# A change to a kernel

A Trainium2 kernel in raw Bass. Each change is traced through the code before it is run; then its result is given, and at the end why.

## The inputs

From the reference program:

~~~python
D_MODEL = 1024
BATCH = 1
SEQ = 512
DEPTH = 2
CHUNK = 64
REC_CHUNK = 16
Q_BLOCK = 128
N_MEM = 256
EPS = 1e-6
MASK_VALUE = -1e30
LB_FLOOR = 1e-30
MLA_HEADS = 4
MLA_Q_LORA = 256
MLA_KV_LORA = 256
MLA_NOPE = 128
MLA_ROPE = 64
MLA_V = 128
MLA_QK = MLA_NOPE + MLA_ROPE
ROPE_THETA = 10000.0
GLA_HEADS = 4
GLA_DK = 32
GLA_DV = 64
GLA_GATE_RANK = 16
GLA_TAU = 16.0
HGRN_HEADS = 4
HGRN_DK = 64
HGRN_DV = 64
D_MIX = MLA_HEADS * MLA_V + GLA_HEADS * GLA_DV + HGRN_HEADS * HGRN_DV
IN_SIZES = (
    MLA_Q_LORA, MLA_KV_LORA, MLA_ROPE,
    GLA_HEADS * GLA_DK, GLA_HEADS * GLA_DK, GLA_HEADS * GLA_DV,
    GLA_GATE_RANK, GLA_HEADS * GLA_DV,
    HGRN_HEADS * HGRN_DK, HGRN_HEADS * HGRN_DK,
    HGRN_HEADS * HGRN_DV, HGRN_HEADS * HGRN_DV,
)
P_IN = sum(IN_SIZES)
CA_HEADS = 4
CA_HEAD_DIM = 128
D_FF = 2816
CONV_WIDTH = 3
kernel_name = 'hybrid_mla_gla_hgrn2_memory_convglu'
~~~

The reference program's inputs, by name, type and shape:

~~~text
x: float32 [1, 512, 1024]
mem: float32 [1, 256, 1024]
positions: int32 [1, 512]
norm_mix: float32 [2, 1024]
w_in: float32 [2, 1024, 2384]
mla_q_lat_norm: float32 [2, 256]
w_q_up: float32 [2, 256, 768]
mla_kv_lat_norm: float32 [2, 256]
w_kv_up: float32 [2, 256, 1024]
mla_q_norm: float32 [2, 192]
mla_k_norm: float32 [2, 192]
gla_w_gate: float32 [2, 16, 128]
gla_b_gate: float32 [2, 128]
gla_out_norm: float32 [2, 64]
hgrn_lb_logits: float32 [2, 256]
hgrn_out_norm: float32 [2, 64]
w_mix_out: float32 [2, 1024, 1024]
norm_ca: float32 [2, 1024]
norm_mem: float32 [2, 1024]
w_ca_q: float32 [2, 1024, 512]
w_ca_kv: float32 [2, 1024, 1024]
ca_q_norm: float32 [2, 128]
ca_k_norm: float32 [2, 128]
w_ca_out: float32 [2, 512, 1024]
norm_ffn: float32 [2, 1024]
w_ffn_in: float32 [2, 1024, 5632]
ffn_conv_w: float32 [2, 3, 2816]
ffn_conv_b: float32 [2, 2816]
w_ffn_out: float32 [2, 2816, 1024]
~~~

## The kernel

This version passes the check below. Parts that the changes do not touch are left out, as marked.

~~~python
def build_trunk(nc, A, out):
    import concourse.bass as bass
    from concourse import mybir
    from contextlib import ExitStack
    import math
    import numpy as np
    f32, f32r, bf16 = mybir.dt.float32, mybir.dt.float32r, mybir.dt.bfloat16
    i32, u8 = mybir.dt.int32, mybir.dt.uint8
    ACT, ALU, AX = mybir.ActivationFunctionType, mybir.AluOpType, mybir.AxisListType
    P = 128
    DEPTH, D, P_IN = A["w_in"].shape
    SEQ = A["x"].shape[1]
    NM = A["mem"].shape[1]
    NT, KD, MT = SEQ // P, D // P, NM // P
    QL, KVL = A["w_q_up"].shape[1], A["w_kv_up"].shape[1]
    NH = 4
    NOPE = VD = P
    QK = A["w_q_up"].shape[2] // NH
    ROPE = QK - NOPE
    GDK, GDV = A["gla_w_gate"].shape[2] // NH, A["gla_out_norm"].shape[1]
    RANK = A["gla_w_gate"].shape[1]
# ... lines 22 to 40 left out
    ROPE_LR = ROPE + RANK
    rows_of, at = {}, 0
# ... lines 43 to 45 left out
        rows_of[name] = (at, n)
        at += n
    ROWS = at
# ... lines 49 to 54 left out
    slabs, slab_at = [], {}
    def slab(name, nk, cols, src):
        slab_at[name] = len(slabs)
# ... lines 58 to 107 left out
    def half_of(name, w, nk_all, half, k0=0):
        for n in range((nk_all + 1) // 2):
            nk = min(2, nk_all - 2 * n)
            slab((name, half, n), nk, HALF, cut(w, k0 + 2 * n, nk, half * HALF, HALF))
    for half in range(2):
# ... lines 113 to 127 left out
    for half in range(2):
# ... lines 129 to 133 left out
        for half in range(2):
            half_of(("ffo", g), A["w_ffn_out"], FCG, half, k0=g * FCG)
    NS = len(slabs)
    RAW, SPLIT, SLAB = 3, 3, 1024
    with ExitStack() as ctx:
# ... lines 139 to 144 left out
        ident = sb("ident", [P, P])
        ones = sb("ones", [P, P])
        LEVELS = (1, 2, 4, 8, 16, 32, 64)
# ... lines 148 to 159 left out
        w_gate = sb("w_gate", [ROPE_LR, NH * GDK])
# ... lines 161 to 164 left out
        gate_tmp = sb("gate_tmp", [P, SEQ])
# ... lines 166 to 169 left out
        base = nc.sbuf_base - ARENA
        def place(name, kb, shape, dt=f32):
            size = 4 * int(np.prod(shape[1:]))
            assert int(kb * KB) + size <= ARENA, name
            return nc.alloc_sbuf_tensor_at(name, shape, dt, offset=base + int(kb * KB))
        x_hi = place("x_hi", 0, [P, KD, SEQ], f32r)
        x_lo = place("x_lo", 16, [P, KD, SEQ], f32r)
        scores_h = place("scores_h", 24, [P, NT, NH, P])
        R0, R1, R2, R3, R4, R5 = 32, 48, 72, 80, 104, 125
# ... lines 179 to 185 left out
        lat = place("lat", R1, [P, 4, SEQ])
# ... lines 187 to 192 left out
        q_sq = place("q_sq", R1, [P, NT, NH * QK])
        k_sq = place("k_sq", R0 + 8, [P, NT, NH * NOPE])
        ya_hi, ya_lo = place("ya_hi", R3 + 4, [P, NH, SEQ], f32r), place("ya_lo", R3 + 12, [P, NH, SEQ], f32r)
        yb_hi, yb_lo = place("yb_hi", R1 + 8, [P, NH, SEQ], f32r), place("yb_lo", R1 + 16, [P, NH, SEQ], f32r)
# ... lines 197 to 199 left out
        o_tok = place("o_tok", R1, [P, NT, 512])
        k_hat = place("k_hat", R1 + 8, [P, 3, NT, P])
        state = place("state", R1 + 14, [P, NT - 1, 512])
        o_sq = place("o_sq", R1 + 20, [P, 2, 512])
        Q, K = place("Q", R4, [P, 3, SEQ]), place("K", R4 + 6, [P, 3, SEQ])
        decay = place("decay", R4 + 12, [P, 3, SEQ])
        decay_m = place("decay_m", R4 + 18, [P, 3, SEQ // 2])
        rope_lr = place("rope_lr", R4 + 18, [ROPE_LR, SEQ])
        bv_tok = place("bv_tok", R5, [P, NT, NH * GDV])
# ... lines 209 to 215 stand in the diff
        cq_tok = place("cq_tok", R3 + 8, [P, NT, NH * P])
        cqT = place("cqT", R3 + 16, [P, NH, SEQ])
        cq_sq = place("cq_sq", R4, [P, NT, NH * P])
        cprobsT = [place(f"cprobsT{i}", R4 + 8 + 10 * i, [P, MT, SEQ]) for i in range(2)]
# ... lines 220 to 222 left out
        gate_in = [place(f"gate_in{i}", 76 + 2.25 * i, [P, CONV - 1 + SEQ]) for i in range(2)]
        conv = [place(f"conv{i}", 81 + 2 * i, [P, SEQ]) for i in range(2)]
        conv_silu = [place(f"conv_silu{i}", 85 + 2 * i, [P, SEQ]) for i in range(2)]
# ... lines 226 to 232 stand in the diff
        pos_i = place("pos_i", R4 + 2, [P, NT], i32)
        pos_f = place("pos_f", R4 + 3, [P, NT])
        ang = place("ang", R4 + 4, [P, NT, ROPE // 2])
        turns_i = place("turns_i", R4 + 5, [P, NT, ROPE // 2], i32)
        turns = place("turns", R4 + 6, [P, NT, ROPE // 2])
        over = place("over", R4 + 7, [P, NT, ROPE // 2])
        freq = place("freq", R4 + 8, [P, ROPE // 2])
        pairs = place("pairs", R4 + 9, [P, len(LEVELS), P // 2])
        pb = [ctx.enter_context(nc.psum_tensor(f"bank{i}", [P, 512], f32)) for i in range(8)]
        names = """lo_split hi_split slab_used spread_in mem_in rows_t gains_ready chain_v chain_a chain_p
            hT_mm h_in h_sq_done h_sq_sum r_cols_mm hk_mm hk_evac x_hi_done x_lo_done r_done r_diag_done r_mm r_bc_done
            lat_mm lat_evac lat_sq_done lat_sq_sum lat_hi_done lat_lo_done lat_ss_mm r_lat_done
            rope_mm rope_lr_done rope_t rope_evac q_mm q_evac k_mm k_evac v_mm v_evac qk_ss qk_r qk_done qkT_mm qkT_evac
            feat_mm feat_evac f_sig q_silu tok_mm tok_evac gate_mm gate_exp gate_min gate_done
            score_mm score_max score_exp probs_done probsT_mm probsT_evac pv_mm pv_hi pv_lo
            qk_prod diag_mm diag_evac decays_done scores_base q_level k_level sweep_mm swept khat_t khat_evac u_mm state_done o_mm o_sq_done o_evac o_ss o_r o_done yT_mm yT_hi yT_lo
            proj_mm h_added mem_r memT_mm m_hi_done m_lo_done ckv_mm ckv_evac ck_ss ck_r ck_done ckT_mm ckT_evac
# ... lines 250 to 252 left out
        S = {n: ctx.enter_context(nc.semaphore(n)) for n in names}
# ... lines 254 to 256 left out
        def gain_of(layer, name, n):
            c = rows_of[name][0] + n
            return gains_all[:, layer, c:c + 1]
# ... lines 260 to 268 left out
            def link(ins):
                count[0] += 1
                ins.then_inc(sem, 1)
                eng.wait_ge(sem, count[0])
# ... lines 273 to 296 left out
        PER_LAYER = dict(
# ... lines 298 to 300 left out
            gate_mm=1, diag_mm=1, score_mm=20, probsT_mm=20, pv_mm=2 * NH, sweep_mm=4 * len(LEVELS), khat_t=3, u_mm=NT - 1,
# ... lines 302 to 311 left out
        def past(layer, name):
            return layer * PER_LAYER[name]
        with nc.Block() as block:
            arrivals, total = [], [0] * RAW
            @block.sync
            def _(sp):
                def x_tile(t):
                    sp.dma_start(x_tok[:, t, :], A["x"][0, t * P:(t + 1) * P, :]).then_inc(x_in[t], 16)
                def small_rows():
                    for name, (r0, n) in rows_of.items():
# ... lines 322 to 326 left out
                        sp.dma_start(rows[r0 - KD:r0 - KD + n, :, :], src).then_inc(S["rows_in"], 16)
# ... lines 328 to 332 left out
                for layer in range(DEPTH):
                    for i, (nk, cols, src) in enumerate(slabs):
                        gi = layer * NS + i
                        if i == slab_at["q_up", 0]:
                            sp.dma_start(w_gate[ROPE:ROPE_LR, :], A["gla_w_gate"][layer]).then_inc(S["spread_in"], 16)
# ... lines 338 to 340 left out
                        if i == slab_at["mix", 1, 0]:
# ... lines 342 to 345 left out
                            for m in range(MT):
                                sp.dma_start(mem_tok[:, m, :], A["mem"][0, m * P:(m + 1) * P, :]).then_inc(S["mem_in"], 16)
# ... lines 348 to 356 left out
                for half in range(2):
                    for t in range(NT):
                        sp.wait_ge(S["h_added"], DEPTH * PER_LAYER["h_added"] - NT * (2 - half) + t + 1)
# ... lines 360 to 459 left out
            released = {}
            freed, count = {}, {}
            @block.tensor
            def _(pe):
                def turn_rows(src, n):
                    for l in range(DEPTH):
                        mm = pe.transpose(pb[6][:, l * P:l * P + n], src[0:n, l, :], ident[0:n, 0:n])
                    mm.then_inc(S["rows_t"], 1)
                pe.wait_ge(S["identity_done"], 1)
                pe.wait_ge(S["logits_in"], 16)
                pe.transpose(pb[7][:, 0:2 * DEPTH], lb_rows[:, :], ident[0:2 * DEPTH, 0:2 * DEPTH]).then_inc(S["lbT"], 1)
                freed[7] = (S["bounds_done"], 1)
                freed[6] = (S["gains_ready"], 1)
                for layer in range(DEPTH):
                    def mark(ins, sem):
                        ins.then_inc(sem, 1)
                        count[id(sem)] = count.get(id(sem), 0) + 1
                        return sem, count[id(sem)]
                    def claim(b):
                        if b in freed:
                            pe.wait_ge(*freed[b])
                    def use(name):
                        nk, cols, _ = slabs[slab_at[name]]
                        i = layer * NS + slab_at[name]
                        pe.wait_ge(S["lo_split"], i + 1)
                        return [w[i % SPLIT][:, 0:nk * cols].rearrange("p (k c) -> p k c", k=nk) for w in (w_hi, w_lo)]
                    def product(o, a, b, first, last):
                        (ah, al), (bh, bl) = a, b
                        pe.matmul(o, ah, bh, start=first, stop=False)
                        pe.matmul(o, ah, bl, start=False, stop=False)
                        return pe.matmul(o, al, bh, start=False, stop=last)
# ... lines 491 to 510 left out
                    def turn_x_first():
                        for t in range(NT):
                            turn_x(0, t, 7)
                        freed[7] = (S["h_in"], KD)
                    def spread_r(n):
                        claim(4)
                        if layer == 0 and n == 0:
                            pe.wait_ge(S["r_diag_done"], 1)
                            src = r_diag[:, :, :].rearrange("p t c -> p (t c)")
                        else:
                            pe.wait_ge(S["h_sq_sum"], past(layer, "h_sq_sum") + 2 * n)
                            src = h_sq[:, 0, :]
                        mark(pe.matmul(pb[4][:, :], ones[:, :], src, start=True, stop=True), S["r_mm"])
                        freed[4] = (S["r_bc_done"], past(layer, "r_bc_done") + n + 1)
                    def r_columns(n):
                        claim(6)
                        pe.wait_ge(S["h_sq_sum"], past(layer, "h_sq_sum") + n)
                        for t in range(NT):
                            mm = pe.matmul(pb[6][:, t:t + 1], h_sq[:, 0, t * P:(t + 1) * P], ones[:, 0:1], start=True, stop=True)
                        mark(mm, S["r_cols_mm"])
                        freed[6] = (S["r_done"], past(layer, "r_done") + n + 1)
                    def turn_back(ts):
                        for t in ts:
                            for half in range(2):
                                b = 4 + 2 * (t % 2) + half
                                claim(b)
                                for c in range(NT):
                                    mm = pe.transpose(pb[b][:, c * P:(c + 1) * P], h[:, half * NT + c, t * P:(t + 1) * P], ident[:, :])
                                mark(mm, S["hk_mm"])
                                freed[b] = (S["hk_evac"], 2 * t + half + 1)
                    def feature_chunk(name, b, w, done, evac, cols=P):
                        claim(b)
                        wh, wl = use(name)
                        for k in range(KD):
                            pe.wait_ge(S["x_lo_done"], past(layer, "x_lo_done") + w * KD + k + 1)
                            mm = product(pb[b][0:cols, :], (wh[:, k, :], wl[:, k, :]), (x_hi[:, k, :], x_lo[:, k, :]),
# ... lines 547 to 552 stand in the diff
                        for i, n in enumerate(names):
                            if i in before:
                                before[i]()
                            wh, wl = use(n)
                            for kk in range(slabs[slab_at[n]][0]):
                                if ready is not None:
                                    pe.wait_ge(*ready(k))
                                (xh, xl), kx = (x, k0 + k) if x2 is None or k < k2 else (x2, k - k2)
                                for t in range(nt):
                                    if k == 0 and not opened:
                                        claim(b0 + t)
                                    c = slice(t * P, (t + 1) * P)
                                    a, b = ((wh[:, kk, c], wl[:, kk, c]), (xh[:, kx, :], xl[:, kx, :])) if turned else \
                                        ((xh[:, kx, c], xl[:, kx, c]), (wh[:, kk, :], wl[:, kk, :]))
                                    mm = product(pb[b0 + t][:, 0:cols], a, b, k == 0 and not opened, k == nk_all - 1)
# ... lines 568 to 573 left out
                    def attend(base, banks, groups, score, n_keys, q_from, values, pT, pr, steps=None, between=lambda i: None):
# ... lines 575 to 577 left out
                        for i in steps or range(items + pv_after(base)):
# ... lines 579 to 589 left out
                            if 0 <= j < items:
# ... lines 591 to 593 left out
                                for c in range(0, sum(n_keys(t) for t in groups[j % n_groups]), P):
                                    mm = pe.transpose(pb[b][:, c:c + P], pr[j % FLIGHT][:, c:c + P], ident[:, :])
                                mark(mm, S["probsT_mm"])
                                freed[b] = (S["probsT_evac"], past(layer, "probsT_evac") + base + j + 1)
                            j = i - pv_after(base)
                            if 0 <= j < items and j % n_groups == n_groups - 1:
                                hd = j // n_groups
                                b = pv_banks[hd % len(pv_banks)]
                                claim(b)
# ... lines 603 to 607 left out
                                                   start=(n == 0), stop=(n == n_blocks - 1))
                                mark(mm, S["pv_mm"])
                                freed[b] = (S["pv_lo"], past(layer, "pv_lo") + base // MLA_ITEMS * NH + hd + 1)
# ... lines 611 to 631 stand in the diff
                    pe.wait_ge(S["lat_sq_sum"], past(layer, "lat_sq_sum") + 2)
                    for n in range(2):
                        for t in range(NT):
                            mm = pe.matmul(pb[1][:, n * NT + t:n * NT + t + 1], lat_sq[:, 2 * n, t * P:(t + 1) * P],
                                           ones[:, 0:1], start=True, stop=True)
                    mark(mm, S["lat_ss_mm"])
                    freed[1] = (S["r_lat_done"], past(layer, "r_lat_done") + 1)
                    claim(6)
                    pe.wait_ge(S["rope_lr_done"], past(layer, "rope_lr_done") + 1)
                    for t in range(NT):
                        mm = pe.transpose(pb[6][:, t * ROPE:(t + 1) * ROPE], rope_lr[0:ROPE, t * P:(t + 1) * P], ident[0:ROPE, 0:ROPE])
                    mark(mm, S["rope_t"])
                    freed[6] = (S["rope_evac"], past(layer, "rope_evac") + 1)
# ... lines 645 to 647 left out
                                    S["q_mm"], (S["q_evac"], past(layer, "q_evac") + NT * n))
                    token_group([("kv_up", 0)], 0, NH * P, L, 2, lambda k: (S["lat_lo_done"], past(layer, "lat_lo_done") + k + 3), S["k_mm"], (S["k_evac"], past(layer, "k_evac") + 0))
                    token_group([("kv_up", 1)], 4, NH * P, L, 2, None, S["v_mm"], (S["v_evac"], past(layer, "v_evac") + 0))
# ... lines 651 to 660 stand in the diff
                            pe.wait_ge(S["qk_done"], past(layer, "qk_done") + z * NT + t + 1)
                            b = 2 * (t % 2)
                            claim(b)
                            for hd in range(NH):
                                mm = pe.transpose(pb[b][:, hd * P:(hd + 1) * P], src[:, t, PAIR * (hd // 2) + P * (hd % 2):][:, 0:P], ident[:, :])
                            mark(mm, S["qkT_mm"])
                            freed[b] = (S["qkT_evac"], past(layer, "qkT_evac") + 2 * (z * NT + t) + 1)
                            claim(b + 1)
                            for r in range(2):
                                mm = pe.transpose(pb[b + 1][:, r * P:(r + 1) * P], src[:, t, PAIR * r + 2 * NOPE:PAIR * (r + 1)], ident[:, :])
                            mark(mm, S["qkT_mm"])
                            freed[b + 1] = (S["qkT_evac"], past(layer, "qkT_evac") + 2 * (z * NT + t) + 2)
                    def tok_unit(name, group, k, ts):
                        wh, wl = use((name, k // 2))
# ... lines 675 to 716 left out
                    def mix_units(where):
                        for u in range(mixed[0], mixed[0] + MIX_UNITS[where]):
                            k, c = u // NT, u % NT
                            wh, wl = use(("mix", 0, k // 2))
# ... lines 721 to 771 left out
                    for n in range(NT):
# ... lines 773 to 789 left out
                        mark(mm, S["o_mm"])
                        freed[b] = (S["o_evac"], past(layer, "o_evac") + n + 1)
                    mix_units("o")
                    for c in range(4):
                        claim(c)
                        for n in range(NT):
                            pe.wait_ge(S["o_done"], past(layer, "o_done") + n + 1)
# ... lines 797 to 818 stand in the diff
                    memory_half(0)
                    token_group([("caq", n) for n in range(KD // 2)], 0, NH * P, X, 0, lambda k: (S["x_lo_done"], past(layer, "x_lo_done") + KD + k + 1),
                                S["cq_mm"], (S["cq_evac"], past(layer, "cq_evac") + 0), before={2: lambda: r_columns(1)})
                    def queries_turned():
                        for t in range(NT):
                            claim(4 + t)
                            pe.wait_ge(S["cq_evac"], past(layer, "cq_evac") + t + 1)
                            for hd in range(NH):
                                mm = pe.transpose(pb[4 + t][:, hd * P:(hd + 1) * P], cq_tok[:, t, hd * P:(hd + 1) * P], ident[:, :])
                            mark(mm, S["cqT_mm"])
                            freed[4 + t] = (S["cqT_evac"], past(layer, "cqT_evac") + t + 1)
                    def keys_turned():
                        pe.wait_ge(S["ck_done"], past(layer, "ck_done") + 1)
                        for r in range(2):
                            claim(2 + r)
# ... lines 834 to 844 left out
                    def steps(*some):
# ... lines 846 to 848 left out
                        attend(MLA_ITEMS, CA_BANKS, CA_GROUPS, ca_score, lambda t: NM, lambda n: 0,
                               lambda n, hd: ckv_tok[:, n, HALF + hd * P:HALF + (hd + 1) * P], cprobsT, cprobs, some)
                    memory_half(1, before={1: operands_turned, 2: lambda: steps(0, 1), 3: lambda: steps(2)})
                    steps(*range(3, NH * len(CA_GROUPS) + pv_after(MLA_ITEMS)))
                    project("cao", NH, lambda k: (S["pv_lo"], past(layer, "pv_lo") + NH + k + 1), X, H_ADDS, 0, k0=NH)
                    project("cao", NH, None, X, H_ADDS, 1, k0=NH)
                    for g in range(FG):
# ... lines 856 to 865 stand in the diff
                            project(("ffo", g), FCG, lambda k: (S["a_lo_done"], past(layer, "a_lo_done") + g * FCG + k + 1), (a_hi, a_lo),
                                    (2 + g) * H_ADDS, half, turned=layer < DEPTH - 1)
            @block.scalar
            def _(act_):
# ... lines 870 to 879 left out
                def gains_in(r0, r1, n):
                    act_.wait_ge(S["rows_t"], n)
                    act_.activation(gains_all[:, :, r0:r1], pb[6][:, 0:DEPTH * P].rearrange("p (l r) -> p l r", l=DEPTH)[:, :, 0:r1 - r0],
                                    ACT.Copy).then_inc(S["gains_ready"], 1)
                    act_.wait_ge(S["gains_ready"], n)
                gains_in(0, KD, 1)
                act_.wait_ge(S["constants_made"], 1)
                for layer in range(DEPTH):
                    def split_through(i):
                        while nsplit[0] <= min(i, DEPTH * NS - 1):
                            k = nsplit[0]
                            n = slabs[k % NS][0] * slabs[k % NS][1]
                            act_.wait_ge(raw_in[k % RAW], arrivals[k])
                            if k >= SPLIT:
                                act_.wait_ge(*released[k - SPLIT])
                            act_.activation(w_hi[k % SPLIT][:, 0:n], raw[k % RAW][:, 0:n], ACT.Copy).then_inc(S["hi_split"], 1)
                            nsplit[0] += 1
                    def ahead(name):
                        split_through(layer * NS + slab_at[name] + SPLIT - 1)
                    def inverse_rms(dst, tmp, ss, n, done):
                        link(act_.activation(tmp, ss, ACT.Ln, bias=eps_c[:, 0:1], scale=1.0 / n))
                        act_.activation(dst, tmp, ACT.Exp, scale=-0.5).then_inc(done, 1)
                    LOG_EXP = "natural_log_exp_and_others"
                    def norm(w, name, ks):
                        for k in ks:
# ... lines 905 to 912 stand in the diff
                        act_.wait_ge(S["r_cols_mm"], past(layer, "r_cols_mm") + n)
                        inverse_rms(small[:, r_col + 8:r_col + 12], small[:, r_col + 4:r_col + 8], pb[6][:, 0:NT], D, S["r_done"])
                    def r_of_rows(n):
                        act_.wait_ge(S["r_mm"], past(layer, "r_mm") + n + 1)
                        inverse_rms(r_bc[:, :], r_bc[:, :], pb[4][:, :], D, S["r_bc_done"])
                    def attend(base, banks, groups, n_keys, scale, pT, pr, y, turns_first, between):
                        score_banks, turn_banks, pv_banks = banks
                        n_groups = len(groups)
                        items = NH * n_groups
                        def exponentials(i):
# ... lines 923 to 926 left out
                            for t in groups[i % n_groups]:
                                n, st = n_keys(t), ATT + base // MLA_ITEMS * NH * NT + hd * NT + t
                                ex = act_.activation(pr[i % FLIGHT][:, c:c + n], pb[score_banks[i % len(score_banks)]][:, c:c + n], ACT.Exp,
                                                     bias=small[:, st + 32:st + 33], scale=scale(hd, t),
# ... lines 931 to 933 left out
                        def turned(j):
# ... lines 935 to 964 left out
                    if layer == 0:
                        split_through(0)
                        for k in range(KD):
                            act_.wait_ge(S["hT_mm"], k + 1)
                            act_.activation(x_hi[:, k, :], pb[k][:, :], ACT.Copy, scale=gain_of(0, "norm_mix", k)).then_inc(S["x_hi_done"], 1)
                        split_through(1)
                        for k in range(1, KD):
                            act_.wait_ge(S["x_lo_done"], k + 1)
# ... lines 973 to 991 left out
                    for n in range(4):
                        ahead(("lat", n))
                        act_.wait_ge(S["lat_evac"], past(layer, "lat_evac") + n + 1)
                        act_.activation(lat_sq[:, n, :], lat[:, n, :], ACT.Square).then_inc(S["lat_sq_done"], 1)
                        g_ = gain_of(layer, "mla_q_lat_norm", n) if n < 2 else gain_of(layer, "mla_kv_lat_norm", n - 2)
                        act_.activation(lat_hi[:, n, :], lat[:, n, :], ACT.Copy, scale=g_).then_inc(S["lat_hi_done"], 1)
# ... lines 998 to 1031 left out
                    for t in range(NT):
                        c = R_QK + 4 * t
                        act_.wait_ge(S["qk_ss"], past(layer, "qk_ss") + t + 1)
                        link(act_.activation(small[:, c + 96:c + 100], small[:, c + 64:c + 68], ACT.Ln, bias=eps_c[:, 2:3]))
                        act_.activation(small[:, c + 128:c + 132], small[:, c + 96:c + 100], ACT.Exp, scale=-0.5).then_inc(S["qk_r"], 1)
                    for t in range(NT):
# ... lines 1038 to 1044 stand in the diff
                        act_.wait_ge(S["qk_ss"], past(layer, "qk_ss") + NT + t + 1)
                        inverse_rms(small[:, c + 128:c + 132], small[:, c + 96:c + 100], small[:, c + 64:c + 68], QK, S["qk_r"])
                    ahead(("bvr", 0))
                    act_.wait_ge(S["gate_min"], past(layer, "gate_min") + 1)
                    act_.activation(decay[:, 0, :], decay[:, 0, :], ACT.Exp, scale=1.0 / TAU).then_inc(S["gate_done"], 1)
                    def qkT(z, ts):
                        dn, dr = ((qT_n, qT_r), (kT_n, kT_r))[z]
                        for t in ts:
                            b = 2 * (t % 2)
                            act_.wait_ge(S["qkT_mm"], past(layer, "qkT_mm") + 2 * (z * NT + t) + 1)
                            act_.activation(dn[:, :, t * P:(t + 1) * P], pb[b][:, :].rearrange("p (h q) -> p h q", h=NH),
                                            ACT.Copy, scale=gain_of(layer, "mla_qk_nope", 0) if z else 1.0).then_inc(S["qkT_evac"], 1)
# ... lines 1057 to 1069 left out
                    act_.activation(decay[:, 1:3, :], decay[:, 1:3, :], ACT.Sigmoid).then_inc(S["f_sig"], 1)
# ... lines 1071 to 1138 left out
                    act_.wait_ge(S["mem_in"], past(layer, "mem_in") + 16 * MT)
# ... lines 1140 to 1146 left out
                    for k in range(KD):
                        act_.wait_ge(S["memT_mm"], past(layer, "memT_mm") + k // 2 + 1)
                        act_.activation(m_hi[:, k, :], pb[4 + k // 2][:, (k % 2) * NM:(k % 2 + 1) * NM], ACT.Copy,
                                        scale=gain_of(layer, "norm_mem", k)).then_inc(S["m_hi_done"], 1)
# ... lines 1151 to 1153 left out
                    def memory_half(half):
                        for m in range(MT):
                            act_.wait_ge(S["ckv_mm"], past(layer, "ckv_mm") + MT * half + m + 1)
# ... lines 1157 to 1171 left out
                    for r in range(2):
                        act_.wait_ge(S["ckT_mm"], past(layer, "ckT_mm") + r + 1)
                        act_.activation(ckT[:, 2 * r:2 * r + 2, :], pb[2 + r][:, :].rearrange("p (h q) -> p h q", h=2), ACT.Copy,
                                        scale=gain_of(layer, "ca_k_norm", 0)).then_inc(S["ckT_evac"], 1)
                    ahead(("ckv", 1, 1))
                    for t in range(NT):
                        act_.wait_ge(S["cqT_mm"], past(layer, "cqT_mm") + t + 1)
                        act_.activation(cqT[:, :, t * P:(t + 1) * P], pb[4 + t][:, :].rearrange("p (h q) -> p h q", h=NH),
                                        ACT.Copy, scale=gain_of(layer, "ca_q_norm", 0)).then_inc(S["cqT_evac"], 1)
# ... lines 1181 to 1197 left out
                    for g in range(FG):
                        for c in range(FCG):
                            n = g * FCG + c
                            ahead(("gate", g, c))
                            ahead(("up", g, c))
# ... lines 1203 to 1211 left out
                            act_.wait_ge(S["act_ready"], past(layer, "act_ready") + n + 1)
                            act_.activation(a_hi[:, c, :], act[n % 2][:, :], ACT.Copy).then_inc(S["a_hi_done"], 1)
                        if g == FG - 1 and layer + 1 < DEPTH:
                            act_.preload_act_table_set(LOG_EXP)
# ... lines 1216 to 1221 stand in the diff
            @block.vector
            def _(dve):
                link = chain(dve, S["chain_v"])
                link(dve.memset(ones[:, :], 1.0))
                inv = (np.float32(THETA) ** (-np.arange(0, ROPE, 2, dtype=np.float32) / np.float32(ROPE))).astype(np.float32)
                for j in range(ROPE // 2 - 1):
                    dve.memset(freq[:, j:j + 1], float(inv[j]))
                link(dve.memset(freq[:, ROPE // 2 - 1:ROPE // 2], float(inv[-1])))
# ... lines 1230 to 1267 left out
                for layer in range(DEPTH):
                    def low_half(w, name, k):
                        dve.wait_ge(S["x_hi_done"], past(layer, "x_hi_done") + w * KD + k + 1)
                        dve.scalar_tensor_tensor(x_lo[:, k, :], h[:, k, :], gain_of(layer + w // 3, name, k), x_hi[:, k, :].bitcast(f32),
                                                 ALU.mult, ALU.subtract).then_inc(S["x_lo_done"], 1)
                    def h_squares(w, half):
# ... lines 1274 to 1276 left out
                        if half:
                            link(dve.tensor_tensor(h_sq[:, 0:2, :], h_sq[:, 0:2, :], h_sq[:, c:c + 2, :], ALU.add))
                            dve.tensor_tensor(h_sq[:, 0, :], h_sq[:, 0, :], h_sq[:, 1, :], ALU.add).then_inc(S["h_sq_sum"], 1)
# ... lines 1280 to 1326 left out
                    def add_to_h(base, half, between=lambda c: None):
                        if base == 0 and layer == 0:
                            dve.wait_ge(S["h_in"], KD)
                        for c in range(NT):
                            k = half * NT + c
                            dve.wait_ge(S["proj_mm"], past(layer, "proj_mm") + base + k + 1)
                            dve.tensor_tensor(h[:, k, :], h[:, k, :], pb[PROJ_BANKS[base // H_ADDS][half] + c][:, :], ALU.add).then_inc(S["h_added"], 1)
                            between(c)
# ... lines 1335 to 1338 left out
                    def add_to_tokens(base):
                        dve.wait_ge(S["hk_evac"], 2 * NT)
                        for half in range(2):
                            for t in range(NT):
                                dve.wait_ge(S["proj_mm"], past(layer, "proj_mm") + base + half * NT + t + 1)
                                c = slice(half * HALF, (half + 1) * HALF)
                                dve.tensor_tensor(h_tok[:, t, c], h_tok[:, t, c], pb[PROJ_BANKS[base // H_ADDS][half] + t][:, :], ALU.add
                                                  ).then_inc(S["h_added"], 1)
# ... lines 1347 to 1349 left out
                    if layer == 0:
                        dve.wait_ge(S["gains_ready"], 1)
                        dve.wait_ge(S["identity_done"], 1)
                        for k in range(KD):
                            dve.wait_ge(S["x_hi_done"], k + 1)
                            dve.scalar_tensor_tensor(x_lo[:, k, :], pb[k][:, :], gain_of(0, "norm_mix", k), x_hi[:, k, :].bitcast(f32),
                                                     ALU.mult, ALU.subtract).then_inc(S["x_lo_done"], 1)
# ... lines 1357 to 1365 left out
                    if layer == 0:
                        dve.wait_ge(S["gains_ready"], 2)
# ... lines 1368 to 1375 left out
                    for n in range(4):
                        dve.wait_ge(S["lat_mm"], past(layer, "lat_mm") + n + 1)
                        dve.tensor_tensor(lat[:, n, :], pb[n][:, :], r_bc[:, :], ALU.mult).then_inc(S["lat_evac"], 1)
                        if n == 1:
                            dve.wait_ge(S["rope_mm"], past(layer, "rope_mm") + 1)
                            dve.tensor_tensor(rope_lr[:, :], pb[5][0:ROPE_LR, :], r_bc[0:ROPE_LR, :], ALU.mult
                                              ).then_inc(S["rope_lr_done"], 1)
# ... lines 1383 to 1396 left out
                    def query(t):
# ... lines 1398 to 1403 left out
                        rope = rope_of(q_tok, t)
# ... lines 1405 to 1410 left out
                    def shared_rope_key():
# ... lines 1412 to 1418 left out
                        dve.tensor_reduce(small[:, R_KR:R_KR + NT], sq, AX.X, ALU.add).then_inc(S["kr_done"], 1)
# ... lines 1420 to 1426 left out
                    def key(t):
                        nope, rope = nope_of(k_tok, t), rope_of(k_tok, t)
# ... lines 1429 to 1431 left out
                        dve.tensor_tensor(rope, kr_rot[:, t, :].unsqueeze(1).unsqueeze(1).to_broadcast([P, 2, 2, ROPE]),
                                          factor.to_broadcast([P, 2, 2, ROPE]), ALU.mult).then_inc(S["qk_done"], 1)
                    dests = [decay[:, 1, :], decay[:, 2, :], Q[:, 1, :], Q[:, 2, :], Q[:, 0, :], K[:, 0, :]]
# ... lines 1435 to 1445 left out
                    for t in range(NT):
                        feature(t + 1)
                        key_squares(t)
# ... lines 1449 to 1455 stand in the diff
                    dve.wait_ge(S["f_sig"], past(layer, "f_sig") + 1)
                    for n in range(2):
                        r, fl = lb_rest[:, n:n + 1], lb_floor[:, n:n + 1]
                        dve.tensor_scalar(K[:, 1 + n, :], K[:, 1 + n, :], r, None, ALU.mult)
                        link(dve.tensor_scalar(decay[:, 1 + n, :], decay[:, 1 + n, :], r, fl, ALU.mult, ALU.add))
                        dve.tensor_scalar(decay[:, 1 + n, :], decay[:, 1 + n, :], 1.0, None, ALU.min)
# ... lines 1462 to 1464 left out
                    def next_queries(x, m):
                        f = slice(1, 3) if x else slice(0, 1)
                        if m == 0:
                            ins = dve.tensor_tensor(Q[:, f, :], Q[:, f, :], decay[:, f, :], ALU.mult)
                        else:
                            q = odd_blocks(Q[:, f, :], m)
                            d = block_decay(m, slice(0, P), f).rearrange("p f (b two) -> p f b two", two=2)[:, :, :, 0:1]
                            ins = dve.tensor_tensor(q, q, d.to_broadcast([P, 1 + x, SEQ // (2 * m), m]), ALU.mult)
# ... lines 1473 to 1501 left out
                    for n in range(NT - 1):
                        dve.wait_ge(S["u_mm"], past(layer, "u_mm") + n + 1)
                        for hh in range(2 * NH):
# ... lines 1505 to 1509 left out
                            else:
                                st = dve.scalar_tensor_tensor(state[r, n, c], state[r, n - 1, c], block_decay(P, r, f)[:, n:n + 1],
# ... lines 1512 to 1530 left out
                        gated(n)
                    for c in range(4):
                        dve.wait_ge(S["yT_hi"], past(layer, "yT_hi") + c + 1)
# ... lines 1534 to 1544 stand in the diff
                    keys = ckv_tok[:, :, 0:HALF].rearrange("p m (h x) -> p m h x", h=NH)
                    key_r = small[:, R_CK + 16:R_CK + 24].rearrange("p (m h) -> p m h", m=MT).unsqueeze(3)
                    dve.wait_ge(S["ckv_evac"], past(layer, "ckv_evac") + MT)
                    link(dve.tensor_tensor(ckv_sq[:, :, :, :], keys, keys, ALU.mult))
                    dve.tensor_reduce(small[:, R_CK:R_CK + 8].rearrange("p (m h) -> p m h", m=MT), ckv_sq[:, :, :, :], AX.X, ALU.add
                                      ).then_inc(S["ck_ss"], 1)
                    dve.wait_ge(S["ck_r"], past(layer, "ck_r") + 1)
                    dve.tensor_tensor(keys, keys, key_r.to_broadcast([P, MT, NH, P]), ALU.mult).then_inc(S["ck_done"], 1)
# ... lines 1553 to 1567 left out
                    for g in range(FG):
                        for c in range(FCG):
# ... lines 1570 to 1573 left out
                            dve.wait_ge(S["ffn_mm"], past(layer, "ffn_mm") + 2 * n + 1)
                            dve.tensor_tensor(gi[:, CONV - 1:], pb[4 * g + 2 * (n % 2)][:, :], r_bc[:, :], ALU.mult).then_inc(S["gate_ready"], 1)
                            dve.wait_ge(S["gate_ready"], past(layer, "gate_ready") + n + 1)
# ... lines 1577 to 1581 left out
                            dve.wait_ge(S["ffn_mm"], past(layer, "ffn_mm") + 2 * n + 2)
                            link(dve.tensor_tensor(up_s[n % 2][:, :], pb[4 * g + 2 * (n % 2) + 1][:, :], r_bc[:, :], ALU.mult))
                            dve.wait_ge(S["silu_done"], past(layer, "silu_done") + 2 * n + 2)
                            dve.tensor_tensor(act[n % 2][:, :], conv_silu[n % 2][:, :], up_s[n % 2][:, :], ALU.mult).then_inc(S["act_ready"], 1)
# ... lines 1586 to 1615 left out
~~~

## The check

Each version is built for the chip and then run in the instruction-level simulator with its race detector on. The run must end, and the outputs must be finite and agree with the reference within bounds. A version can fail by a data race, a semaphore race, a deadlock, NaN or inf, wrong values, a read of memory that it has not written, or a refusal by the build. The simulator fills memory that was never written with NaN and refuses most reads of bytes that still belong to an earlier tile. The race detector takes semaphore waits and drains, with what follows from them, as order. Queue order serves between TensorE's matmuls and transposes, except in the row-tile case below; on another engine it does not order a compute instruction's write after an earlier compute instruction's read, whatever the distance. It also counts as data races, when nothing orders them, two engines on one PSUM bank and 32-partition quadrant, reads included; two matmuls from different row tiles of one tiling mode into one bank and quadrant; and two Pool instructions in which different Q7 cores both read or both write the same 16 partitions, the cores being counted from each operand's start partition. A wait on an engine's compute instruction covers its earlier compute instructions. Most reads of SBUF or PSUM bytes last written under another tensor's name are refused, padding included.

## Change 1, to the kernel above

~~~diff
--- before.py
+++ after.py
@@ -209,7 +209,7 @@
         ci_tok = place("ci_tok", R5 + 4, [P, NT, NH * HDV])
         sg_tok = place("sg_tok", R5 + 8, [P, NT, 512])
         mem_tok = place("mem_tok", R0, [P, MT, D])
-        m_hi, m_lo = place("m_hi", R1, [P, KD, NM], f32r), place("m_lo", R1 + 8, [P, KD, NM], f32r)
+        m_hi, m_lo = place("m_hi", R1, [P, KD, NM], f32r), place("m_lo", R5 + 4, [P, KD, NM], f32r)
         ckv_tok = place("ckv_tok", R2, [P, MT, D])
         ckv_sq = place("ckv_sq", R3, [P, MT, NH, P])
         ckT = place("ckT", R3 + 4, [P, NH, NM])
@@ -226,7 +226,7 @@
         up_s = [place(f"up_s{i}", 89 + 2 * i, [P, SEQ]) for i in range(2)]
         act = [place(f"act{i}", 93 + 2 * i, [P, SEQ]) for i in range(2)]
         mix_rows, rows = place("mix_rows", R4 + 17, [KD, DEPTH, P]), place("rows", R4 + 20, [P, DEPTH, P])
-        junk = place("junk", R5 + 8, [P, D], bf16)
+        junk = place("junk", R5 + 1, [P, D], bf16)
         junk_v = place("junk_v", R5 + 4, [P, NH, QK], bf16)
         lb_rows = place("lb_rows", R4 + 0, [DEPTH * 2, P])
         lb_t = place("lb_t", R4 + 1, [P, 8, 2, DEPTH])
@@ -547,6 +547,18 @@
                                          k == 0, k == KD - 1)
                         released[layer * NS + slab_at[name]] = mark(mm, done)
                         freed[b] = evac
+                    def chunk_pair(names, banks, w, dones, evacs):
+                        for ks in (range(KD // 2), range(KD // 2, KD)):
+                            for name, b, done, evac in zip(names, banks, dones, evacs):
+                                if ks[0] == 0:
+                                    claim(b)
+                                wh, wl = use(name)
+                                for k in ks:
+                                    pe.wait_ge(S["x_lo_done"], past(layer, "x_lo_done") + w * KD + k + 1)
+                                    mm = product(pb[b][:, :], (wh[:, k, :], wl[:, k, :]), (x_hi[:, k, :], x_lo[:, k, :]), k == 0, k == KD - 1)
+                                if ks[-1] == KD - 1:
+                                    released[layer * NS + slab_at[name]] = mark(mm, done)
+                                    freed[b] = evac
                     def token_group(names, b0, cols, x, k0, ready, done, evac, nt=NT, before={}, x2=None, k2=None, opened=False, turned=False):
                         nk_all = sum(slabs[slab_at[n]][0] for n in names)
                         k = 0
@@ -611,21 +623,24 @@
                             between(i)
                     if layer == 0:
                         transpose_x()
-                    for n in range(4):
-                        feature_chunk(("lat", n), n, 0, S["lat_mm"], (S["lat_evac"], past(layer, "lat_evac") + n + 1))
-                        if n == 1:
-                            if layer == 0:
-                                claim(6)
-                                pe.wait_ge(S["rows_in"], 16 * (len(rows_of) - 2))
-                                turn_rows(rows, ROWS - KD)
-                                freed[6] = (S["gains_ready"], 2)
-                                turn_x_first()
-                            else:
-                                r_columns(0)
-                                spread_r(0)
-                            feature_chunk("rope", 5, 0, S["rope_mm"], (S["rope_lr_done"], past(layer, "rope_lr_done") + 1), ROPE_LR)
-                            if layer == 0:
-                                spread_r(0)
+                    def lat_evac(n):
+                        return (S["lat_evac"], past(layer, "lat_evac") + n + 1)
+                    if layer == 0:
+                        for n in range(2):
+                            feature_chunk(("lat", n), n, 0, S["lat_mm"], lat_evac(n))
+                        claim(6)
+                        pe.wait_ge(S["rows_in"], 16 * (len(rows_of) - 2))
+                        turn_rows(rows, ROWS - KD)
+                        freed[6] = (S["gains_ready"], 2)
+                        turn_x_first()
+                    else:
+                        chunk_pair([("lat", n) for n in range(2)], (0, 1), 0, [S["lat_mm"]] * 2, [lat_evac(n) for n in range(2)])
+                    feature_chunk("rope", 5, 0, S["rope_mm"], (S["rope_lr_done"], past(layer, "rope_lr_done") + 1), ROPE_LR)
+                    if layer:
+                        r_columns(0)
+                    spread_r(0)
+                    for n in range(2, 4):
+                        feature_chunk(("lat", n), n, 0, S["lat_mm"], lat_evac(n))
                     X = (x_hi, x_lo)
                     feature_chunk(("feat", 0), 0, 0, S["feat_mm"], (S["feat_evac"], past(layer, "feat_evac") + 1))
                     claim(1)
@@ -651,10 +666,10 @@
                     for n in range(1, len(FEATS)):
                         feature_chunk(("feat", n), n % 4, 0, S["feat_mm"], (S["feat_evac"], past(layer, "feat_evac") + n + 1))
                         if n == 2:
-                            claim(4)
+                            claim(7)
                             pe.wait_ge(S["spread_in"], past(layer, "spread_in") + 16 * (1 + len(spread_of)))
-                            mark(pe.matmul(pb[4][:, :], w_gate[ROPE:ROPE_LR, :], rope_lr[ROPE:ROPE_LR, :], start=True, stop=True), S["gate_mm"])
-                            freed[4] = (S["gate_min"], past(layer, "gate_min") + 1)
+                            mark(pe.matmul(pb[7][:, :], w_gate[ROPE:ROPE_LR, :], rope_lr[ROPE:ROPE_LR, :], start=True, stop=True), S["gate_mm"])
+                            freed[7] = (S["gate_min"], past(layer, "gate_min") + 1)
                     def transpose_qk(z, ts):
                         src = (q_tok, k_tok)[z]
                         for t in ts:
@@ -797,22 +812,23 @@
                             mm = pe.transpose(pb[c][:, n * P:(n + 1) * P], o_tok[:, n, c * P:(c + 1) * P], ident[:, :])
                         mark(mm, S["yT_mm"])
                         freed[c] = (S["yT_lo"], past(layer, "yT_lo") + c + 1)
-                    def project(name, nk, ready, x, base, half, k0=0, x2=None, k2=None, turned=True):
+                    def project(name, nk, ready, x, base, half, k0=0, before={}, x2=None, k2=None, turned=True):
                         token_group([(name, half, n) for n in range((nk + 1) // 2)], PROJ_BANKS[base // H_ADDS][half], HALF, x, k0, ready,
-                                    S["proj_mm"], (S["h_added"], past(layer, "h_added") + base + NT * half), x2=x2, k2=k2, turned=turned)
+                                    S["proj_mm"], (S["h_added"], past(layer, "h_added") + base + NT * half), before=before, x2=x2, k2=k2, turned=turned)
                     YA, YB = (ya_hi, ya_lo), (yb_hi, yb_lo)
                     token_group([("mix", 0, n) for n in range(2, 4)], 4, HALF, YB, 0, lambda k: (S["yT_lo"], past(layer, "yT_lo") + k + 1),
                                 S["proj_mm"], (S["h_added"], past(layer, "h_added")), opened=True, turned=True)
-                    project("mix", KD, None, YA, 0, 1, x2=YB, k2=NH)
-                    pe.wait_ge(S["mem_in"], past(layer, "mem_in") + 16 * MT)
-                    for c in range(KD // 2):
-                        claim(4 + c)
-                        for k in range(2):
-                            for m in range(MT):
-                                mm = pe.transpose(pb[4 + c][:, k * NM + m * P:k * NM + (m + 1) * P],
-                                                  mem_tok[:, m, (2 * c + k) * P:(2 * c + k + 1) * P], ident[:, :])
-                        mark(mm, S["memT_mm"])
-                        freed[4 + c] = (S["m_lo_done"], past(layer, "m_lo_done") + 2 * c + 2)
+                    def memory_turned():
+                        pe.wait_ge(S["mem_in"], past(layer, "mem_in") + 16 * MT)
+                        for c in range(KD // 2):
+                            claim(4 + c)
+                            for k in range(2):
+                                for m in range(MT):
+                                    mm = pe.transpose(pb[4 + c][:, k * NM + m * P:k * NM + (m + 1) * P],
+                                                      mem_tok[:, m, (2 * c + k) * P:(2 * c + k + 1) * P], ident[:, :])
+                            mark(mm, S["memT_mm"])
+                            freed[4 + c] = (S["m_lo_done"], past(layer, "m_lo_done") + 2 * c + 2)
+                    project("mix", KD, None, YA, 0, 1, before={3: memory_turned}, x2=YB, k2=NH)
                     def memory_half(half, before={}):
                         token_group([("ckv", half, n) for n in range(KD // 2)], 4 - 4 * half, HALF, (m_hi, m_lo), 0,
                                     lambda k: (S["m_lo_done"], past(layer, "m_lo_done") + k + 1), S["ckv_mm"], (S["ckv_evac"], past(layer, "ckv_evac") + MT * half), nt=MT, before=before)
@@ -856,10 +872,14 @@
                         for c in range(FCG):
                             n = g * FCG + c
                             b = 4 * g + 2 * (n % 2)
-                            feature_chunk(("gate", g, c), b, 2, S["ffn_mm"], (S["gate_ready"], past(layer, "gate_ready") + n + 1))
-                            feature_chunk(("up", g, c), b + 1, 2, S["ffn_mm"], (S["act_ready"], past(layer, "act_ready") + n + 1))
+                            evacs = [(S[e], past(layer, e) + n + 1) for e in ("gate_ready", "act_ready")]
                             if n == 0:
+                                chunk_pair([("gate", g, c), ("up", g, c)], (b, b + 1), 2, [S["ffn_mm"]] * 2, evacs)
+                                continue
+                            feature_chunk(("gate", g, c), b, 2, S["ffn_mm"], evacs[0])
+                            if n == 1:
                                 spread_r(1)
+                            feature_chunk(("up", g, c), b + 1, 2, S["ffn_mm"], evacs[1])
                             if layer == DEPTH - 1 and n in (1, 3):
                                 turn_back((n - 1, n))
                         for half in range(2):
@@ -905,8 +925,6 @@
                             act_.wait_ge(S["h_added"], past(layer, "h_added") + (w - 1 if w < 3 else 3) * H_ADDS + k + 1)
                             act_.activation(x_hi[:, k, :], h[:, k, :], ACT.Copy,
                                             scale=gain_of(layer + w // 3, name, k)).then_inc(S["x_hi_done"], 1)
-                        if w == 3 and ks[-1] == KD - 1:
-                            split_through((layer + 1) * NS + 1)
                         for k in ks:
                             act_.activation(h_sq[:, k, :], h[:, k, :], ACT.Square).then_inc(S["h_sq_done"], 1)
                     def r_of_columns(n, r_col):
@@ -1038,7 +1056,7 @@
                         ahead(("feat", t + 2))
                         if t == 2:
                             act_.wait_ge(S["gate_mm"], past(layer, "gate_mm") + 1)
-                            link(act_.activation(gate_tmp[:, :], pb[4][:, :], ACT.Abs, bias=gain_of(layer, "gla_b_gate", 0)))
+                            link(act_.activation(gate_tmp[:, :], pb[7][:, :], ACT.Abs, bias=gain_of(layer, "gla_b_gate", 0)))
                             link(act_.activation(gate_tmp[:, :], gate_tmp[:, :], ACT.Exp, scale=-1.0))
                             act_.activation(gate_tmp[:, :], gate_tmp[:, :], ACT.Ln, bias=ones[:, 0:1]).then_inc(S["gate_exp"], 1)
                         c = R_QK + 4 * (NT + t)
@@ -1216,6 +1234,7 @@
                             ahead((("ffo", g), 1, 3))
                             norm(3, "norm_mix", range(KD // 2))
                             ahead((("ffo", g), 1, FCG // 2 - 1))
+                            split_through((layer + 1) * NS + 1)
                             norm(3, "norm_mix", range(KD // 2, KD))
                         else:
                             ahead((("ffo", g), 1, FCG // 2))
@@ -1449,7 +1468,7 @@
                         if t:
                             key(t - 1)
                     dve.wait_ge(S["gate_exp"], past(layer, "gate_exp") + 1)
-                    link(dve.tensor_scalar(decay[:, 0, :], pb[4][:, :], gain_of(layer, "gla_b_gate", 0), 0.0, ALU.add, ALU.min))
+                    link(dve.tensor_scalar(decay[:, 0, :], pb[7][:, :], gain_of(layer, "gla_b_gate", 0), 0.0, ALU.add, ALU.min))
                     dve.tensor_tensor(decay[:, 0, :], decay[:, 0, :], gate_tmp[:, :], ALU.subtract).then_inc(S["gate_min"], 1)
                     key(NT - 1)
                     feature(len(FEATS) - 1)
@@ -1534,11 +1553,11 @@
                         dve.tensor_tensor(yb_lo[:, c, :], pb[c][:, :], yb_hi[:, c, :].bitcast(f32), ALU.subtract
                                           ).then_inc(S["yT_lo"], 1)
                     add_with_norm(0, 0, 1, "norm_ca")
-                    add_to_h(0, 1)
                     for k in range(KD):
                         dve.wait_ge(S["m_hi_done"], past(layer, "m_hi_done") + k // 2 * 2 + 2)
                         dve.scalar_tensor_tensor(m_lo[:, k, :], pb[4 + k // 2][:, (k % 2) * NM:(k % 2 + 1) * NM], gain_of(layer, "norm_mem", k),
                                                  m_hi[:, k, :].bitcast(f32), ALU.mult, ALU.subtract).then_inc(S["m_lo_done"], 1)
+                    add_to_h(0, 1)
                     for k in range(KD // 2, KD):
                         low_half(1, "norm_ca", k)
                     h_squares(1, 1)
~~~

### Trace

**1. Hunks in order.**
- `m_lo` moves from `R1 + 8` to `R5 + 4`.
- `junk` moves from `R5 + 8` to `R5 + 1`.
- A new `chunk_pair` interleaves two feature chunks by halves of KD.
- The lat/rope block: in layer 1, `rope` now precedes `r_columns(0)` and `spread_r(0)`, and lat 0/1 go through `chunk_pair`.
- The gate matmul moves from bank 4 to bank 7, with its ACT and DVE readers.
- `project` gains `before`, and the memory transposes become `memory_turned`, run before slab 3 of mix half 1.
- The FFN: n = 0 becomes a pair, and `spread_r(1)` moves after gate 1.
- ACT `split_through((layer + 1) * NS + 1)` moves ahead of the second half of `norm(3)`.
- DVE `add_to_h(0, 1)` moves behind the `m_lo` loop.

**2. Arena bytes (KB).** `m_hi` is 8·256·4 = 8 KB at 48..56, and `m_lo` is 129..137. `yb_hi` is 56..64, which the old `m_lo` covered. Since mix half 1 slab 3 still reads `yb` while `m_lo` may be written, the move is needed and removes that overlap. `m_hi` touches `o_tok` (48..56) only; PE read `o_tok` in the yT transposes, which precede `memT_mm`, and ACT waits on `memT_mm`, which covers them. `mem_tok` is 32..40 and `ya` is 84..100, so neither meets the new concurrency.

**3. Who holds 129..137?** Of the printed places, `ci_tok` is 129..133, `sg_tok` 133..141, `junk_v` 129..130.5. `ci_tok` is a PE operand of the recurrence, and the DVE write follows `m_hi_done`, hence `memT_mm`, hence earlier PE work. If DVE reads `sg_tok` in `gated(n)`, queue order would not order the write. The order runs instead through `o_done`, on which PE waits before the yT transposes, then `yT_hi`, on which DVE waits. All 8 KB of `m_lo` is written by k = 0..7 before PE reads slice k at `m_lo_done` + k + 1, so no byte keeps another name. The cross-attention places that are printed end at `cprobsT1`, 122..126.

**4. `junk` at 126..128.** It is 1024·2 = 2 KB, inside `bv_tok` (125..129), and it clears `m_lo`. `cprobsT1` ends at 126, and `rows` is 124..125, so start-up does not meet it. Its use is in left-out lines. The name fits a discarded elementwise output. A use beside the ACT `mem_in` wait would follow the yT evacuations, and so the PE reads of `bv_tok`.

**5. `memory_turned` in mid-group.** Mix half 0 uses banks 4..7 with `freed` on `h_added`. `claim(4 + c)` therefore waits for DVE to drain half 0. Half 1 holds `PROJ_BANKS[0][1]`, whose value is left out; half 0 is opened in banks 4..7 and yT uses 0..3, so half 1 beside a live half 0 must lie outside 4..7. Could it block? It needs `mem_in`, whose DMA is issued ahead of slab `("mix", 1, 0)`, and DVE `add_with_norm(0, 0, …)`, which still precedes everything moved. Slab 3 then needs only its split.

**6. DVE order.** DVE now waits on `m_hi_done` before it adds half 1. Does ACT need `h_added` of half 1 before `m_hi`? That would be a cycle: m_hi, h_added, m_lo, m_hi. The second half of `norm(1)` is in left-out lines. The old DVE order ran `m_lo` before `low_half(1, …, 4..7)`, which fits an ACT order with `m_hi` first, but no printed line states it. PE is safe: `memT_mm` no longer waits for half 1. `memory_half(0)` claims banks 4 and 5 on `m_lo_done`, and caq waits for `x_lo_done` KD + k + 1, which for k = 4..7 DVE reaches after `add_to_h(0, 1)`. The per-bank pairing `k // 2 * 2 + 2` still keeps ACT and DVE off one bank together.

**7. Gate in bank 7.** `kv_up` 1 fills banks 4..7, so `claim(7)` waits for the last `v_evac` rather than the first. The printed ACT loop around the gate and DVE's `key_squares` loop contain no `v_evac`, so it is issued outside them. Feature chunks use banks 0..3 (n % 4). ACT and DVE both read `pb[7]`, ordered by `gate_exp`, and `freed[7]` becomes `gate_min`. `gate_min` needs `feature(4)`, and PE issues every feature chunk without claiming bank 7 again. No bank-4 reader of the gate remains in the printed code.

**8. `chunk_pair`.** Layer 1 trips: lat0 k 0..3, lat1 k 0..3, lat0 k 4..7, lat1 k 4..7. Banks 0 and 1 differ, so `start` in one clears no bits of the other; the Trainium skill's PSUM page confines the clear to one bank. Two of three split slots are held, and lat1 needs only the release of slab NS − 2. Marks come in the old order, so `lat_mm` and `ffn_mm` keep their counts.

**9. The moved split.** Slab NS + 1 waits for `released[NS - 2]`, which is ffo half 1 slab 4 of 0..5. PE reaches it from half-1 work that needs `a_lo_done` and the banks, not the second half of `norm(3)`. ACT is merely held until then, and the last slab was already split by `ahead((('ffo', g), 1, 3))`, which reaches NS − 1.

**10. `rope` before `r_columns(0)` in layer 1.** PE needs the rope slab before it gives `r_cols_mm` and `r_mm`. Rope's position in the slab list is left out; the order of use puts it third. If ACT waits in `r_of_columns` before splitting it, PE and ACT hang. Those ACT lines are left out. In layer 0, however, the passing code already ran `rope` before `spread_r(0)`, so there at least ACT splits rope without waiting for `r_mm`. Layer 1 is not shown.

**11. `spread_r(1)` after gate 1.** This is the same shape: gate 1 is the third FFN slab by order of use, and `r_of_rows(1)` sits in left-out lines. Either `ahead(("gate", 0, 0))` precedes it or not. The banks are sound: gate 1 in 2, spread in 4, up 1 in 3; last-layer `turn_back` claims 4 on `r_bc_done`. DVE drains gate 0 after `r_bc`, and bank 0 is reclaimed only at n = 2.

**12. Call forms.** `project` inserts `before` ahead of `x2`, and all callers pass `x2`, `k0` and `turned` by keyword. `released` is filled for both pair slabs, so the ACT lookup finds them.

**13. Weighing.** No printed line gives a race or wrong value. The only live danger is a hang, if ACT's unseen order waits for r before the third slab (steps 10, 11) or for half 1 before `m_hi` (step 6). Layer 0's order and the old DVE order point the other way. The riskiest new access is `m_lo` over `sg_tok`, closed by the DVE wait on `yT_hi`. The forecast is a pass, with deadlock as the alternative.

Verdict before the run: it passes the check (chance of passing: 66 in 100).

### Result

The version passed the check. It also gave the right result on a Trainium2 chip.

## Why change 1 passed

A near version read memory that it had not written, or went out of bounds:

~~~text
RuntimeError: Attempt to read data for sbuf tensor yb_hi_74 (id: 62) accessed memory that's potentially conflicting with
  - m_lo_96 (line 174, 
~~~

From that version to this one:

~~~diff
--- before.py
+++ after.py
@@ -210,5 +210,5 @@
         sg_tok = place("sg_tok", R5 + 8, [P, NT, 512])
         mem_tok = place("mem_tok", R0, [P, MT, D])
-        m_hi, m_lo = place("m_hi", R1, [P, KD, NM], f32r), place("m_lo", R1 + 8, [P, KD, NM], f32r)
+        m_hi, m_lo = place("m_hi", R1, [P, KD, NM], f32r), place("m_lo", R5 + 4, [P, KD, NM], f32r)
         ckv_tok = place("ckv_tok", R2, [P, MT, D])
         ckv_sq = place("ckv_sq", R3, [P, MT, NH, P])
@@ -227,5 +227,5 @@
         act = [place(f"act{i}", 93 + 2 * i, [P, SEQ]) for i in range(2)]
         mix_rows, rows = place("mix_rows", R4 + 17, [KD, DEPTH, P]), place("rows", R4 + 20, [P, DEPTH, P])
-        junk = place("junk", R5 + 8, [P, D], bf16)
+        junk = place("junk", R5 + 1, [P, D], bf16)
         junk_v = place("junk_v", R5 + 4, [P, NH, QK], bf16)
         lb_rows = place("lb_rows", R4 + 0, [DEPTH * 2, P])
~~~

The weak place is mix half 1. `before={3: memory_turned}` puts the memory transposes ahead of slab 3, whose k = 6 and 7 read `yb_hi`/`yb_lo` slices 2 and 3 (`k2=NH`, 4). DVE writes `m_lo` after `m_hi_done`, which follows `memT_mm`, an increment now issued before those matmuls. Nothing makes DVE wait for slab 3.

At `R1 + 8`, `m_lo` (8·256·4 = 8 KB, 56..64) covers exactly the bytes of `yb_hi` (4·512·4 = 8 KB). The near version differs only in that place and `junk`, and its message names that pair: a read of `yb_hi` meeting `m_lo`.

The line that keeps this version right is `place("m_lo", R5 + 4, …)`, at 129..137 KB. `junk` at 133..135 would lie inside it, so it moves to 126..128. That second overlap alone was not run.

In the kernel before the change, the transposes came after the whole of `project("mix", KD, …)`, so the same wait on `memT_mm` covered every read of `yb`. The deciding rules are the message's refusal of a read of bytes last written under another name, and the stated check that a wait covers an engine's earlier instructions, not later ones.

The trace in hindsight. Step 2 decided it: the old `m_lo` lay on `yb_hi` while slab 3 still read it. Its words "touches `o_tok` (48..56) only" are false: `lat` (48..56) and `q_sq` (48..60) are also placed there, though `m_hi` did not move.

Step 13 named a hang as the live danger and `sg_tok` as the riskiest new access of the new place; the near run shows the old place failing at `yb_hi`, as step 2 had said. The pass settles the hang doubts of steps 6, 10 and 11, which rested on left-out ACT lines. Step 4's use of `junk` and step 3's reader of `sg_tok` rested on unseen lines as well.

To carry over. When transposes are pulled ahead of the last slab of a matmul group, check whether any buffer written after their semaphore shares bytes with an operand that the remaining slab still reads, then check the new place against every name already there.
